# A change to a kernel

A Trainium2 kernel in raw Bass. Each change is traced through the code before it is run; then its result is given, and at the end why.

## The inputs

From the reference program:

~~~python
D_MODEL = 1024
BATCH = 1
SEQ = 256
DEPTH = 1
HEAD_DIM = 64
NSA_HEADS = 8
NSA_GROUPS = 2
NSA_REP = NSA_HEADS // NSA_GROUPS
CMP_BLOCK = 32
CMP_STRIDE = 16
CMP_HIDDEN = 256
SEL_BLOCK = 64
SEL_TOPK = 16
NSA_WINDOW = 512
NSA_QBLOCK = 128
SWA_HEADS = 8
SWA_KV_HEADS = 2
SWA_REP = SWA_HEADS // SWA_KV_HEADS
SWA_WINDOW = 128
SWA_QBLOCK = 128
D_FF = 4 * D_MODEL
NUM_BUCKETS = 32
MAX_DISTANCE = 1024
N_BIAS_HEADS = NSA_HEADS + SWA_HEADS
RMS_EPS = 1e-6
NSA_Q_DIM = NSA_HEADS * HEAD_DIM
NSA_KV_DIM = NSA_GROUPS * HEAD_DIM
SWA_Q_DIM = SWA_HEADS * HEAD_DIM
SWA_KV_DIM = SWA_KV_HEADS * HEAD_DIM
IN_SIZES = (NSA_Q_DIM,) + (NSA_KV_DIM,) * 6 + (3 * NSA_HEADS, SWA_Q_DIM, SWA_KV_DIM, SWA_KV_DIM, D_MODEL, D_MODEL)
IN_DIM = int(sum(IN_SIZES))
IN_OFFSETS = tuple(int(o) for o in np.cumsum(IN_SIZES)[:-1])
EPS = 1e-6
POOL_WINDOWS = (2, 4, 8, 16)
POOL_GROUPS = 4
POOL_WIDTH = D_MODEL // 2
POOL_GROUP_DIM = POOL_WIDTH // POOL_GROUPS
DN_HEADS = 8
CONV_WIDTH = 4
def setup_inputs(seed=0):
    out = dict(first_inputs(seed))
    for name, value in second_inputs(seed + 1).items():
        if name != "x":
            out[name + "_2"] = value
    return out
def setup_inputs(seed=0):
    import zlib
    import numpy as np
    out = dict(_drawn_inputs(seed))
    spreads = {}
    factors = {'attn_sinks': 6.288, 'dn_norm_w_2': 4.043, 'ffn_norm_w_2': 2.957}
    for name, (base, spread) in spreads.items():
        noise = np.random.default_rng([zlib.crc32(name.encode()), seed]).standard_normal(out[name].shape)
        drawn = base * np.exp(spread * noise) if base else spread * noise
        out[name] = jnp.asarray(drawn.astype(out[name].dtype))
    for name, factor in factors.items():
        out[name] = (out[name] * factor).astype(out[name].dtype)
    return out
~~~

## The kernel

This version passes the check below. Parts that the changes do not touch are left out, as marked.

~~~python
import math
from contextlib import ExitStack
import concourse.bass as bass
import numpy as np
from concourse import mybir
P = 128
T = 256
D = 1024
KC = D // P
F32 = mybir.dt.float32
F32R = mybir.dt.float32r
BF16 = mybir.dt.bfloat16
# ... lines 13 to 18 left out
RAW = 4
OPEN = 2
SPLIT = 4
LATE = 73
FIRST_GROUP = 8
# ... lines 24 to 30 stand in the diff
    of = lambda n, first, last: [(n, i) for i in range(first, last)]
    light = of("ga", 0, 8) + of("z", 0, 5) + of("xa", 0, 4) + of("z", 5, 8)
    start, beside = made[0:OPEN] + [("ba", 0)], []
    for i in range(OPEN, len(made)):
# ... lines 35 to 46 left out
class Queue:
    def __init__(self, sem):
        self.sem = sem
        self.items = []
        self.count = 0
# ... lines 52 to 55 left out
    def dma(self, dst, src, sem, value, *after):
        self.items.append((lambda e: e.dma_start(dst, src), after, sem, 16))
# ... lines 58 to 60 left out
        for fn, after, sem_up, up in self.items:
# ... lines 62 to 69 left out
class DmaQueue:
    def __init__(self):
        self.items = []
        self.count = {}
        self.sems = {}
    def __call__(self, dst, src, sem, *after):
        self.items.append((dst, src, sem, after))
# ... lines 77 to 79 left out
    def play(self, eng):
        passed = {}
        for dst, src, sem, after in self.items:
# ... lines 83 to 86 left out
            eng.dma_start(dst, src).then_inc(sem, 16)
# ... lines 88 to 99 left out
class Bank:
    def __init__(self, t):
        self.t = t
        self.free = None
# ... lines 104 to 106 left out
VCOLS = 408
# ... lines 108 to 149 left out
def pack_piece(w, item):
# ... lines 151 to 157 left out
    elif kind == "up":
        rows = np.concatenate([head_cols(0, r) for r in range(4)])
# ... lines 160 to 183 left out
def constants():
# ... lines 185 to 193 left out
    oh = np.zeros((33, 2, 384), np.float32)
# ... lines 195 to 221 left out
    for col, name in ((G_MIX_PRE, "norm_mix_pre"), (G_MIX_POST, "norm_mix_post"), (G_MLP_PRE, "norm_mlp_pre"),
                      (G_MLP_POST, "norm_mlp_post"), (G_MIX2, "mix_norm_w_2"), (G_FFN2, "ffn_norm_w_2")):
        prm[:, col:col + 8] = w[name].reshape(KC, P).T
    for col, name in ((POS_K, "cmp_pos_k"), (POS_V, "cmp_pos_v")):
# ... lines 226 to 244 left out
class Core:
    def __init__(self, nc, ctx):
        self.nc = nc
        self.ctx = ctx
        sem = self.sem
        self.pe = Queue(sem("s_pe"))
        self.act = Queue(sem("s_act"))
        self.dve = Queue(sem("s_dve"))
        self.pool = Queue(sem("s_pool"))
        self.dma = DmaQueue()
        ps = [ctx.enter_context(nc.psum_tensor(f"ps{i}", [P, 1024 if i == 2 else 512], F32)) for i in (0, 1, 2, 4, 5, 6, 7)]
        self.wide = ps[2][:]
        self.banks = [Bank(t) for t in ps[0:2] + [self.wide[:, 0:512], self.wide[:, 512:]] + ps[3:]]
        self.base = -(-nc.sbuf_base // 32) * 32
        self.end = nc.sbuf_usable_end
    def sem(self, name):
        return self.ctx.enter_context(self.nc.semaphore(name))
    def mem(self, name, shape, dtype, at):
        size = int(np.prod(shape[1:])) * (2 if dtype == BF16 else 4)
        assert self.base + at + size <= self.end, (name, self.base + at + size - self.end)
        return self.nc.alloc_sbuf_tensor_at(name, list(shape), dtype, offset=self.base + at)
    def mm(self, out, lhsT, rhs, start, stop, *after):
        return self.pe(lambda e: e.matmul(out, lhsT, rhs, start=start, stop=stop, skip_group_check=True), *after)
    def mms(self, calls, *after):
        def run(e):
            for out, lhsT, rhs, start, stop in calls:
                last = e.matmul(out, lhsT, rhs, start=start, stop=stop, skip_group_check=True)
            return last
        return self.pe(run, *after)
# ... lines 274 to 279 left out
    def fn(self, out, src, func, *after, bias=None, scale=None, accum=None):
        kw = {}
        if bias is not None:
            kw["bias"] = bias
        if scale is not None:
            kw["scale"] = scale
        if accum is not None:
            kw["accum_out"] = accum
        return self.act(lambda e: e.activation(out, src, func, **kw), *after)
    @staticmethod
    def copy(q, out, src, *after):
        return q(lambda e: e.tensor_copy(out, src), *after)
# ... lines 292 to 295 left out
    def tt(q, out, a, b, op, *after):
        return q(lambda e: e.tensor_tensor(out, a, b, op), *after)
# ... lines 298 to 324 left out
class Stream:
    def __init__(self, K, raw_at, split_at, srcs):
        self.K = K
        self.srcs = srcs
        self.raw = K.mem("raw", [P, RAW, D], F32, raw_at)
        self.hi = K.mem("whi", [P, SPLIT, D], F32R, split_at)
        self.lo = K.mem("wlo", [P, SPLIT, D], F32R, split_at + SPLIT * D * 4)
        self.sems = [K.sem(f"s_raw{i}") for i in range(RAW)]
        self.loaded = []
        self.parts = []
        self.used = []
        self.taken = 0
        self.rest = [K.dve]
        self.fewer = None
# ... lines 339 to 345 left out
    def load(self):
# ... lines 347 to 349 left out
        self.loaded.append(self.K.dma(self.raw[:, n % RAW, 0:w], self.srcs[n], self.sems[n % RAW], raw_free))
    def split(self):
        K, n = self.K, len(self.parts)
        w = self.width(n)
        s, old = self.place(n)
        raw, hi, lo = self.raw[:, n % RAW, 0:w], self.hi[:, s, 0:w], self.lo[:, s, 0:w]
        slot_free = self.used[old] if old >= 0 else None
        t_hi = K.fn(hi, raw, ACT.Copy, self.loaded[n], slot_free)
        t_lo = K.tt(self.rest[n % len(self.rest)], lo, raw, hi, ALU.subtract, t_hi)
# ... lines 359 to 367 left out
    def get(self):
# ... lines 369 to 372 left out
        return self.hi[:, s, 0:w], self.lo[:, s, 0:w], self.parts[n]
    def done(self, token):
        self.used.append(token)
def product(K, out, w, x, first, last, free):
# ... lines 377 to 379 left out
    for k in range(n):
        hi, lo, t = x[k]
        token = K.mms([(out, w_hi[k], hi, first and k == 0, False), (out, w_hi[k], lo, False, False)],
                      t, t_hi, free if k == 0 else None)
    token = K.mms([(out, w_lo[k], x[k][0], False, last and k == n - 1) for k in range(n)], t_lo)
    return token
RAW_AT = 0
SPLIT_AT = RAW * D * 4
A_AT = SPLIT_AT + 2 * SPLIT * D * 4
# ... lines 389 to 398 stand in the diff
        self.u_lo = mem("u_lo", [P, KC, T], F32R, A_AT + KC * T * 4)
        at = CST_AT
        self.cst = mem("cst", [P, N_CST], F32, at)
        at += N_CST * 4
        self.prm = mem("prm", [P, N_PRM], F32, at)
        at += N_PRM * 4
        self.ones = mem("ones", [P, P], F32, at)
        at += P * 4
        self.col = mem("col", [P, 2], F32, at)
        self.eps = mem("eps", [P, 1], F32, at + 32)
        self.ident = self.cst[:, C_ID:C_ID + P]
        self.hT = mem("hT", [P, KC, T], F32, WORK)
        s_x = [self.sem(f"s_x{i}") for i in range(4)]
        self.prm_in = self.dma(self.prm[:], ins["prm"], self.sem("s_prm"))
        self.ones_set = self.fill(self.dve, self.ones[:], 1.0)
        self.eps_set = self.fill(self.dve, self.eps[:], EPS)
        wst = ins["wst"]
        srcs = [wst[i, :, 0:WIDTH.get(it[0], D)] for i, it in enumerate(self.order)]
        srcs += [ins["down"][b] for b in range(P)] + [ins["uprow"][b] for b in range(P)]
        self.stream = Stream(self, RAW_AT, SPLIT_AT, srcs)
        self.x_in = []
        self.stream.load()
        for i in range(4):
            self.x_in.append(self.dma(self.hT[:, 2 * i:2 * i + 2, :], ins["xT"][:, 2 * i:2 * i + 2, :], s_x[i]))
        at = WORK + 123520
        self.sq = mem("sq", [P, 4, T], F32, at)
        self.un = mem("un", [P, 4, T], F32, at + 4096)
        self.nrm = [mem(f"nrm{i}", [P, T], F32, at + 8192 + 1024 * i) for i in range(4)]
        self.scale = mem("scale", [P, T], F32, WORK + 141664)
        self.nrm.append(self.scale)
        self.sq_free = [None] * 4
        self.un_free = [None] * 4
        self.ring = self.banks[0:2]
        self.turn = 0
        self.group = 3 * KC
        self.late = []
        self.pace = 1
    def squared(self, k, src, *ready):
        s = 1 + (k - 1) % 3 if k else 0
        return self.fn(self.sq[:, s, :], src, ACT.Square, *ready, self.sq_free[s])
    def square_sum(self, k, squares, bank, adder=None, share=KC - 1):
        s = 1 + (k - 1) % 3 if k else 0
        put = lambda s, start, *after: self.mm(bank.t[:, 0:T], self.ones[:], self.sq[:, s, :], start, k == KC - 1,
                                               self.ones_set, bank.free if start else None, *after)
        if adder is None or k >= share:
            if adder is not None and k == share:
                self.sq_free[0] = put(0, True, self.added)
            self.sq_free[s] = put(s, k == 0, squares)
        elif k == 0:
            self.added = squares
        else:
            self.added = self.sq_free[s] = self.tt(adder, self.sq[:, 0, :], self.sq[:, 0, :], self.sq[:, s, :], ALU.add,
                                                   squares, self.added)
        return self.sq_free[s]
# ... lines 453 to 455 left out
        bank.free = m = self.fn(mean[:], bank.t[:, 0:T], ACT.Identity, summed, self.eps_set, bias=self.eps[:], scale=1.0 / D)
# ... lines 457 to 459 left out
    def ready_table(self, after, out=None, src=None):
        out, src = (self.nrm[1][:, 0:1], self.ones[:, 0:1]) if out is None else (out, src)
# ... lines 462 to 468 left out
        end = self.mms([(bank.t[:, i:i + 1], self.scale[0:1, P * i:P * i + P], self.ones[0:1, 0:1], True, True)
                        for i in range(2)], scaled, bank.free)
        bank.free = self.copy(self.dve, self.col[:], bank.t[:, 0:2], end)
# ... lines 472 to 480 left out
    def gained(self, k, gain, ready, old):
        hi, lo = self.u_hi[:, k, :], self.u_lo[:, k, :]
# ... lines 483 to 488 left out
    def normed_parts(self, k, normed, old):
        hi, lo = self.u_hi[:, k, :], self.u_lo[:, k, :]
# ... lines 491 to 493 left out
        bank = self.ring[self.turn % len(self.ring)]
# ... lines 495 to 499 left out
    def col_piece(self, x):
        bank = self.next_bank()
        hi, lo, t = self.stream.get()
        cut = lambda a: [a[:, P * k:P * k + P] for k in range(KC)]
        end = product(self, bank.t[:, 0:T], (cut(hi), cut(lo), t), x, True, True, bank.free)
# ... lines 505 to 507 left out
        bank = self.next_bank()
        if lead is not None:
            lead(bank)
        hi, lo, (t_hi, t_lo) = self.stream.get()
# ... lines 512 to 526 left out
    def opening(self, n, chunk, between):
        took = [(self.next_bank(), self.stream.get()) for _ in range(n)]
        x = []
        for k in range(KC):
            x.append(chunk(k))
            hi, lo, t = x[k]
# ... lines 533 to 541 left out
        for end in ends:
            self.stream.done(end)
        return x, [(bank, end) for (bank, _), end in zip(took, ends)]
    def first_block(self):
        h_ready, firsts, scaled = self.first_mixer()
        return self.mlp(h_ready, firsts, scaled)
    def first_mixer(self):
        pe, act, dve, pool = self.pe, self.act, self.dve, self.pool
        mem, ins, B, cst, prm, ident = self.mem, self.ins, self.banks, self.cst, self.prm, self.ident
        at = lambda x: WORK + x
# ... lines 552 to 554 left out
        V = mem("V", [P, 2, VCOLS], F32, at(19456))
        sig = [mem(f"sig{i}", [P, KC, T], F32, at(22784 + 8192 * i)) for i in range(2)]
# ... lines 557 to 575 left out
        S, E, ET = ([mem(f"{n}{j}", [P, 384], F32, at(c + 3072 * i + 1536 * j if j < 2 else 135808 + 1536 * i))
                     for j in range(3)] for i, n in enumerate(("S", "E", "ET")))
        tmp = mem("tmp", [P, 2, 512], F32, at(c + 9216))
        oa = mem("oa", [P, 2, 512], F32, at(c + 13312))
        ob = mem("ob", [P, 2, 512], F32, at(c + 17408))
# ... lines 581 to 594 left out
        relb = mem("relb_s", [33, 16], F32, at(c + 1536))
        oh = mem("oh_s", [33, 2, 384], F32, at(8192))
        R = mem("R", [8, 2, 384], F32, at(11264))
# ... lines 598 to 605 stand in the diff
        for n, dst in (("cst", self.cst[:]), ("w2k", w2k[:]), ("w2v", w2v[:])):
            got[n] = self.dma(dst, ins[n], self.sem("s_" + n))
        got["sink"] = self.dma(nsink[:, 0, :], ins["sink"].to_broadcast([P, 8]), self.sem("s_sink"))
        z_in = {}
        def tables(i):
            hs = slice(4 * i, 4 * i + 4)
            z_in[i] = self.dma(Z[:, hs, :], diag[:, hs, :], self.sem(f"s_z{i}"), rows_out)
        self.ring = [B[0], B[1], B[6], B[5]]
# ... lines 614 to 627 stand in the diff
            r_sb = B[2 + s].free = self.fn(R[:, s, :], B[2 + s].t[0:8, 0:384], ACT.Copy, r_ps[s])
        rows_out = act.dma(scratch.rearrange("(s h) m -> h s m", s=2), R[:], self.sem("s_rows"), 16, r_sb)
        scaled = self.rsqrt_mean(B[7], summed, None)
        self.stream.rest = [pool]
# ... lines 632 to 634 left out
        sink_neg = self.ts(dve, nsink[:, 1, :], nsink[:, 0, :], -1.0, None, ALU.mult, None, got["sink"])
        ready = {}
        scale = self.scale
        def compress_input(i):
            bank, end = firsts[i]
            halves = lambda t: t.rearrange("p (t o) -> p o t", o=2)
            for g in range(2):
                rows = slice(64 * g, 64 * g + 64)
                for o in range(2):
                    moved = self.tt(dve, XK[64 * o:64 * o + 64, i, g, :], halves(bank.t[rows, 0:T])[:, o, :],
                                    halves(scale[rows, :])[:, o, :], ALU.mult, end, scaled)
            bank.free = moved
            taps = XK[:, i, :, :].rearrange("p g (n o) -> p o g n", o=8)
            for half in range(2):
                pos = prm[:, (POS_K, POS_V)[i] + 8 * half:(POS_K, POS_V)[i] + 8 * half + 8]
                dst = XP[:, i, 8 * half:8 * half + 8, :].rearrange("p o (g n) -> p o g n", g=2)
                for g in range(2):
                    a = self.tt(dve, dst[:, :, g, :], taps[:, :, g, half:half + 15],
                                pos.unsqueeze(2).to_broadcast([P, 8, 15]), ALU.add, moved, self.prm_in)
# ... lines 654 to 664 left out
        def values():
            ends = [None, None]
            for i in range(4):
                hi, lo, (t_hi, t_lo) = self.stream.get()
# ... lines 669 to 690 left out
        def hidden(i):
# ... lines 692 to 709 left out
            def square():
# ... lines 711 to 739 left out
        self.stream.rest = [pool]
        def rest():
# ... lines 742 to 822 left out
        def compressed():
# ... lines 824 to 827 left out
            src = bank.t[:, 0:128].rearrange("p (i j n) -> p i j n", i=2, j=2)
# ... lines 829 to 876 left out
            for t in range(2):
                end = self.mm(bank.t[:], cT[:, t, :], VB[:], True, True, t_ready, vc_ready, bank.free)
                yield
                dst = oa[:, t, :].rearrange("p (h d) -> p h d", d=64)
                part = tmp[:, t, :].rearrange("p (h d) -> p h d", d=64)
                bank.free = self.tt(dve, part, bank.t[:].rearrange("p (h d) -> p h d", d=64),
                                   cm[:, t, 3, :].unsqueeze(2).to_broadcast([P, 8, 64]), ALU.mult, end, f,
                                   ready["o", 1, 0], ready["o", 1, 4])
                ready["oa", t] = self.tt(dve, dst, dst, part, ALU.add, bank.free)
                yield
        o_parts = [None] * 8
        def turn_out(j, bank):
            src = (oa, ob)[j // 4]
            need = [ready["oa", 0], ready["oa", 1]] if j < 4 else [ready["o", 2, 0], ready["o", 2, 4]]
            end = self.transposes([(bank.t[:, P * i:P * i + P], src[:, i, P * (j % 4):P * (j % 4) + P], ident)
# ... lines 892 to 903 left out
        def attention():
# ... lines 905 to 921 left out
                if steps is None and ("hid", 1) in ready and ("o", 1, 4) in ready:
                    steps = finish_first()
            for _ in steps:
# ... lines 925 to 934 stand in the diff
        def raised(j, i, bank):
            hi, lo, t = self.stream.get()
            for o in range(2):
                cut = lambda a: [a[:, T * k + P * o:T * k + P * o + P] for k in range(4)]
                end = product(self, bank.t[:, T * o:T * o + T], (cut(hi), cut(lo), t), o_parts[4 * j:4 * j + 4], True,
# ... lines 940 to 942 left out
        def gated(j, k, bank, end, old):
            o = k % 2
            dst = yt[0][:, k, :] if j == 0 else yt[1][:, o, :]
            return self.stt(dve, dst, sig[j][:, k, :], 1.0, bank.t[:, T * o:T * o + T], ALU.add, ALU.mult, end,
                            ready["sig", j, k], old)
# ... lines 948 to 974 left out
        for k in range(KC):
            bank, end = firsts[k] if k < OPEN else self.col_piece(y_parts)
            squares = self.squared(k, bank.t[:, 0:T], end)
            bank.free = self.fn(v[:, k, :], bank.t[:, 0:T], ACT.Copy, end)
# ... lines 979 to 983 left out
            summed = self.square_sum(k, squares, B[7], pool)
# ... lines 985 to 989 left out
    def renew(self, v, kept, summed, h_ready, post, gain, x_read):
        B = self.banks
        scaled = self.rsqrt_mean(B[7], summed, None)
        self.stream.rest = [self.pool]
        self.stream.ahead()
        self.stream.rest = [self.dve]
# ... lines 996 to 1014 left out
    def mlp(self, h_ready, begun, scaled):
        dve, B = self.dve, self.banks
        u, firsts = begun
        at = WORK + 8192
# ... lines 1019 to 1034 left out
        def back(f, c, piece):
            hi, lo, t = piece
# ... lines 1037 to 1060 left out
        for c in range(KC):
            for j in range(2):
                end = back(30 + j, c, pieces[j])
            if c % 2:
                for i in (c - 1, c):
                    squares[i] = self.squared(i, out(i), end)
                    if i < share:
                        self.square_sum(i, squares[i], B[7], self.pool, share)
                kept += [self.copy(dve, v[:, i, :], out(i), squares[c]) for i in (c - 1, c)]
# ... lines 1070 to 1072 left out
        for i in range(share, KC):
            summed = self.square_sum(i, squares[i], B[7], self.pool, share)
        self.turn = 0
        return self.renew(v, kept, summed, h_ready, G_MLP_POST, G_MIX2, x_read)
    def second_mixer(self, h_ready, begun, scaled):
        pe, act, dve, pool = self.pe, self.act, self.dve, self.pool
        mem, ins, B, cst, prm, ident = self.mem, self.ins, self.banks, self.cst, self.prm, self.ident
        u, firsts = begun
        scale = self.scale
        at = lambda x: WORK + x
# ... lines 1083 to 1089 left out
        ya_hi = mem("ya_hi", [P, 4, T], F32R, at(c + 16768))
# ... lines 1091 to 1093 left out
        zs = mem("zs", [P, 8, T], F32, at(61824))
        sig = [mem(f"sig2_{j}", [P, KC, T], F32, at(70016 + 8192 * j)) for j in range(2)]
# ... lines 1096 to 1100 left out
        rows = mem("rows", [16, T], F32, at(LANE))
        c = 135808
        tab = {}
        for n, w in (("ba", 32), ("beta", 16), ("x", 16), ("ax", 16), ("e", 16), ("ln", 16), ("sp", 16), ("g", 16),
                     ("gc", 16), ("egc", 16), ("dgl", 8), ("kd", 8), ("bge", 8), ("ss", 32), ("sg", 32), ("s1", 32),
                     ("s2", 32), ("r", 32), ("hb", 16), ("par", 24), ("os", 16), ("o1", 16), ("o2", 16), ("o3", 16), ("of", 16)):
# ... lines 1107 to 1113 stand in the diff
            got[n] = act.dma(dst, src, self.sem("s_" + n), 16, h_ready)
        par = tab["par"]
        got["alog"] = act.dma(par[:, 0:8], ins["alog"].to_broadcast([P, 8]), self.sem("s_alog"), 16, h_ready)
        got["dtb"] = act.dma(par[:, 8:16], ins["dtb"].to_broadcast([P, 8]), self.sem("s_dtb"), 16, h_ready)
        two = lambda n: tab[n][:].rearrange("p (t h) -> p t h", t=2)
        made, ready = {}, {}
        waiting, summed, sqc_free = [], [], [None] * 2
        norms = lambda n: tab[n][:].rearrange("p (h j t) -> p h j t", j=2, t=2)
        def logits():
            hi, lo, t = self.stream.get()
            cut = lambda a: [a[:, 16 * k:16 * k + 16] for k in range(KC)]
            end = product(self, B[7].t[0:16, 0:T], (cut(hi), cut(lo), t), u, True, True, B[7].free)
            self.stream.done(end)
            B[7].free = ready["rows"] = self.tt(dve, rows[:], B[7].t[0:16, 0:T], scale[0:16, :], ALU.mult, end, scaled)
        def turn_logits():
            end = self.transposes([(B[7].t[:, 16 * i:16 * i + 16], rows[:, P * i:P * i + P], ident[0:16, 0:16])
                                   for i in range(2)], ready["rows"], B[7].free)
            B[7].free = ready["ba"] = self.copy(dve, tab["ba"][:], B[7].t[:, 0:32], end)
        left = [0, 1, 2]
        sums_made = lambda g: all(("sum", n, h) in made for n in "kq" for h in DELTA_HEADS[g])
        def lead(bank):
            self.pieces += 1
            summed[:] = [w[0:3] for w in waiting if w[3] < self.pieces - 1]
            waiting[:] = [w for w in waiting if w[3] >= self.pieces - 1]
            for m, (n, h, s) in enumerate(summed):
                sqc_free[s] = self.mms([(bank.t[:, T + 2 * m + i:T + 2 * m + i + 1], sqc[:, s, P * i:P * i + P],
                                         self.ones[:, 0:1], True, True) for i in range(2)], made["sq", n, h], bank.free)
        def piece():
            bank, end = yield from self.col_steps(u, lead)
            for m, (n, h, s) in enumerate(summed):
                made["sum", n, h] = self.copy(dve, norms("ss")[:, h, "kq".index(n), :],
                                              bank.t[:, T + 2 * m:T + 2 * m + 2], end)
            if summed:
                left[:] = [g for g in left if not sums_made(g) or scales(g)]
            del summed[:]
            return bank, end
        def convolve(n, h, bank, end):
# ... lines 1151 to 1167 left out
            def square():
# ... lines 1169 to 1173 left out
            made["tail"] = [silu] + ([square] if n != "v" else [])
        def scales(g):
# ... lines 1176 to 1183 left out
            def newton():
                a = self.tt(dve, part("s1"), part("sg"), part("sg"), ALU.mult, step["g"])
                b = self.stt(dve, part("s2"), part("s1"), -0.5, part("ss"), ALU.mult, ALU.mult, a)
                b = self.stt(dve, part("r"), part("s2"), 1.5, part("sg"), ALU.add, ALU.mult, b)
# ... lines 1188 to 1193 stand in the diff
            a = self.stt(dve, two("ax"), two("x"), -1.0, two("x"), ALU.mult, ALU.max, a)
            b = self.fn(two("e"), two("ax"), ACT.Exp, a, scale=-1.0)
            ea = self.fn(par[:, 16:24], par[:, 0:8], ACT.Exp, got["alog"])
            c = self.fn(two("beta"), bt, ACT.Tanh, ready["ba"], scale=0.5)
            ready["beta"] = self.ts(dve, two("beta"), two("beta"), 0.5, 0.5, ALU.mult, ALU.add, c)
            ready["hb"] = self.ts(dve, two("hb"), two("beta"), 0.5, None, ALU.mult, None, ready["beta"])
            yield
            b = self.fn(two("ln"), two("e"), ACT.Ln, b, bias=1.0)
            b = self.stt(dve, two("sp"), two("x"), 0.0, two("ln"), ALU.max, ALU.add, b)
            ready["g"] = self.stt(dve, two("g"), two("sp"), -1.0, par[:, 16:24].unsqueeze(1).to_broadcast([P, 2, 8]),
                                  ALU.mult, ALU.mult, b, ea)
            yield
# ... lines 1206 to 1220 stand in the diff
            a = self.tt(dve, xp[:, g, 16:], bank.t[:, 0:T], scale[:], ALU.mult, end, pads)
            bank.free = a
            src = xp[:, g, :]
            for n in range(g + 1):
                w = 1 << n
                dst = win[:, n % 2, :]
                a = self.tt(pool, dst[:, 16:], src[:, 16:], src[:, 16 - w:16 + T - w], ALU.add, a, pads,
                            ready.get("pl_done"))
                src = dst
            a = self.tt(pool, pl[:, g, :], src[:, 16:], share[:, g, :], ALU.mult, a, got["share"])
            ready["pl_done"] = ready["pooled", g] = self.tt(pool, pl[:, g, :], pl[:, g, :], xp[:, g, 16:], ALU.subtract,
# ... lines 1232 to 1234 left out
        def pool_map():
            hi, lo, (t_hi, t_lo) = self.stream.get()
            for g in range(4):
# ... lines 1238 to 1240 left out
                end = self.mms([(o, hi[:, w], pl_hi[:, g, :], True, False), (o, hi[:, w], pl_lo[:, g, :], False, False),
                                (o, lo[:, w], pl_hi[:, g, :], False, True)], t_hi, t_lo, ready["pl", g], bank.free)
                factor = prm[:, POOL_SCALE + g:POOL_SCALE + g + 1]
                ready["ya", g] = bank.free = self.split_times(ya_hi[:, g, :], ya_lo[:, g, :], o, factor, end)
# ... lines 1245 to 1247 left out
        def pool_up(i):
            bank = self.next_bank()
            hi, lo, (t_hi, t_lo) = self.stream.get()
            for o in range(2):
# ... lines 1252 to 1254 left out
                for g in range(4):
                    calls += [(dst, hi[:, w[g]], ya_hi[:, g, :], g == 0, False), (dst, hi[:, w[g]], ya_lo[:, g, :], False,
                                                                                False)]
                calls += [(dst, lo[:, w[g]], ya_hi[:, g, :], False, g == 3) for g in range(4)]
                while calls:
                    end = self.mms(calls[:self.group], t_hi, t_lo, [ready["ya", g] for g in range(4)], bank.free)
# ... lines 1261 to 1264 left out
            for k in (2 * i, 2 * i + 1):
                bank.free = ready["y0", k] = self.stt(dve, y0[:, k, :], sig[0][:, k, :], 1.0,
# ... lines 1267 to 1307 left out
        self.group = GROUPS[2]
# ... lines 1309 to 1311 left out
        self.stream.rest = [pool]
# ... lines 1313 to 1329 left out
        self.stream.rest = [pool]
        def rest():
# ... lines 1332 to 1334 left out
            while d_parts[5] is None:
# ... lines 1336 to 1349 left out
        def dn_chunk(k, pieces):
            d_hi, d_lo, t = d_parts[k]
            c = slice(P * k, P * k + P)
# ... lines 1353 to 1359 stand in the diff
            for name, off, w in (("L", 0, 256), ("u", 0, 256), ("C", 256, 256), ("VN", 256, 128), ("spare", 512, 256),
                                 ("XY", 768, 512), ("DT", 768, 256), ("D", 1024, 256), ("Z", 1280, 256),
                                 ("diff", 1280, 256), ("wT", 1280, 128), ("S", 1408, 128), ("kbeg", 1536, 128),
# ... lines 1363 to 1366 left out
        spread = lambda ap: ap.unsqueeze(2).to_broadcast([P, 2, P])
        def delta(h, lane):
            t, (p0, p1) = lane
            kT, qT, vT = (qkv[n][:, h, :] for n in "kqv")
            tk = [slice(P * i, P * i + P) for i in range(2)]
            q2 = lambda bank, i: bank.t[:, P * i:P * i + P]
            pair = lambda bank, i: bank.t[:, T * i:T * i + T].rearrange("p (t f) -> p t f", t=2)
# ... lines 1374 to 1382 stand in the diff
            dt = self.tt(dve, t["DT"][:], t["diff"][:], upp, ALU.min, a)
            eb = self.fn(t["EB"][:, 0, :], q2(p0, 1), ACT.Exp, a, t.get("free"))
            p0.free = eb
# ... lines 1386 to 1388 left out
            end = self.mms([(q2(p1, i), kT[:, tk[i]], kT[:, tk[i]], True, True) for i in range(2)]
                           + [(q2(p1, 2 + i), kT[:, tk[i]], qT[:, tk[i]], True, True) for i in range(2)],
                           kn, made["q", h], p1.free)
            for i in range(2):
                l = self.stt(dve, t["L"][:, i, :], q2(p1, i), col("beta", i, h), t["D"][:, i, :], ALU.mult, ALU.mult,
                             end, d, beta)
# ... lines 1395 to 1398 left out
            c_ready = self.tt(pool, t["C"][:], t["L"][:], level(0), ALU.mult, l, got["blocks"])
            yield
            turned = self.transposes([(q2(p0, i), kT[:, tk[i]], ident) for i in range(2)]
                                     + [(q2(p0, 2 + i), vT[:, tk[i]], ident) for i in range(2)], made["v", h], p0.free)
            kdec = self.fn(t["kdec"][:, 0, :], q2(p0, 0), ACT.Copy, turned, kd, scale=tab["kd"][:, h:h + 1])
            kbeg = self.fn(t["kbeg"][:, 0, :], q2(p0, 1), ACT.Copy, bge, scale=tab["bge"][:, h:h + 1])
            for i in range(2):
                vb = self.fn(t["vb"][:, i, :], q2(p0, 2 + i), ACT.Copy, hb, scale=col("hb", i, h))
            p0.free = vb
            Y, X = t["XY"][:, 0:2, :], t["XY"][:, 2:4, :]
            yield
            end = self.transposes([(q2(p1, i), t["C"][:, i, :], ident) for i in range(2)], c_ready, p1.free)
            x = self.tt(dve, X, both(ident), t["C"][:], ALU.subtract, c_ready)
            p1.free = y = self.tt(dve, Y, both(ident), pair(p1, 0), ALU.subtract, end, at_ready)
            yield
            for n in range(1, LEVELS):
                end = self.mms([(q2(p0, i), t["L"][:, i, :], Y[:, i, :], True, True) for i in range(2)], l, y, p0.free)
                if n > 1:
                    turned = self.transposes([(q2(p1, 2 + i), Y[:, i, :], ident) for i in range(2)], y, p1.free)
                    p1.free = x = self.fn(X, pair(p1, 1), ACT.Copy, turned)
                z = p0.free = self.tt(dve, t["Z"][:], pair(p0, 0), level(n), ALU.mult, end, got["blocks"])
                yield
                end = self.mms([(q2(p1, i), X[:, i, :], t["Z"][:, i, :], True, True) for i in range(2)], z, x, p1.free)
                p1.free = y = self.tt(dve, Y, Y, pair(p1, 0), ALU.subtract, end)
                yield
            end = self.mms([(q2(p0, i), Y[:, i, :], t["vb"][:, i, :], True, True) for i in range(2)]
                           + [(q2(p0, 2), t["kbeg"][:, 0, :], Y[:, 1, :], True, True)], y, vb, kbeg, p0.free)
            uu = self.fn(t["u"][:], pair(p0, 0), ACT.Copy, end)
            w = p0.free = self.fn(t["wT"][:, 0, :], q2(p0, 2), ACT.Copy, end)
# ... lines 1428 to 1465 left out
        d_hi = mem("d_hi", [P, 8, T], F32R, at(8192))
# ... lines 1467 to 1469 left out
        d_parts, on_free, od_free = [None] * 8, [None] * 2, [None] * 2
        def out_norm(hs):
            part = lambda n: two(n)[:, :, hs.start:hs.stop]
            rq = norms("r")[:, hs.start:hs.stop, 1, :].rearrange("p h t -> p t h")
            a = self.tt(dve, part("o1"), rq, rq, ALU.mult, [ready["rqk", g] for g in range(3) if DELTA_HEADS[g].start in hs])
# ... lines 1475 to 1480 left out
            for h in hs:
                s = h % 2
                ready["on", h] = [self.fn(on[:, s, i, :], oraw[:, i, h, :], ACT.Copy, ready["o", h], f, on_free[s],
                                          scale=two("of")[:, i, h:h + 1]) for i in range(2)]
# ... lines 1485 to 1488 left out
        def turn_out(h):
            s, bank = h % 2, B[6 + h % 2]
            end = self.transposes([(bank.t[:, P * i:P * i + P], on[:, s, i, :], ident) for i in range(2)], ready["on", h],
                                  bank.free)
            on_free[s] = end
            bank.free = a = self.stt(dve, od[:, s, :], bank.t[:, 0:T], prm[:, DN_W:DN_W + 1], zs[:, h, :], ALU.mult,
                                     ALU.mult, end, ready["z", h], od_free[s])
            t = self.split(d_hi[:, h, :], d_lo[:, h, :], od[:, s, :], a)
            od_free[s] = t
            d_parts[h] = (d_hi[:, h, :], d_lo[:, h, :], t)
        def branch():
# ... lines 1500 to 1507 left out
                        next(early, None)
            ready["heads"] = True
            for _ in early:
# ... lines 1511 to 1519 stand in the diff
        self.stream.rest = [dve, pool]
        for k in (6, 7):
            ends = dn_chunk(k, begun)
        for end in ends:
            self.stream.done(end)
        for k in range(KC):
            o = k % 2
            bank, end = (begun[k][0], ends[k]) if k < len(begun) else self.col_piece(d_parts)
            bank.free = a = self.stt(dve, yt[:, o, :], sig[1][:, k, :], 1.0, bank.t[:, 0:T], ALU.add, ALU.mult, end,
                                     ready["sig", 1, k], y_free[o])
# ... lines 1530 to 1537 left out
        self.stream.rest = [dve]
        for k in range(KC):
# ... lines 1540 to 1542 left out
            bank.free = self.tt(dve, self.hT[:, k, :], self.hT[:, k, :], bank.t[:, 0:T], ALU.add, end, h_ready[k])
            h.append(bank.free)
            if k == KC - 1:
                self.keep(0, h)
            for j in [k - 1] * (k > 0) + [k] * (k == KC - 1):
# ... lines 1548 to 1554 stand in the diff
        return self.banks[4 + i + 2 * f]
    def keep(self, f, h):
        for i in range(2):
            bank = self.sums(i, f)
            kept = self.mms([(bank.t[:, P * j:P * j + P], self.hT[:, 4 * f + j, P * i:P * i + P], self.ident, j == 0,
                              False) for j in range(4)], h[4 * f:4 * f + 4], bank.free)
        return kept
    def experts(self, h_ready, summed, x_read, kept):
        pe, act, dve, pool = self.pe, self.act, self.dve, self.pool
        mem, ins, B, cst, prm, ident = self.mem, self.ins, self.banks, self.cst, self.prm, self.ident
        scaled = self.rsqrt_mean(B[3], summed, None)
        at = lambda x: WORK + x
# ... lines 1567 to 1584 left out
        assert c + 26624 + 128 <= 131072, c
# ... lines 1586 to 1592 left out
        both = mem("both", [P, P, 4], F32, CST_AT + 512)
# ... lines 1594 to 1596 left out
        got = {"iota": act.dma(iota[:], ins["iota"].to_broadcast([P, P]), self.sem("s_iota"), 16),
               "keys": act.dma(keys[:], ins["keys"], self.sem("s_keys"), 16, h_ready)}
# ... lines 1599 to 1613 left out
        ready = {}
# ... lines 1615 to 1731 left out
        def ones(out, n, j, *after):
# ... lines 1733 to 1748 left out
        def gates(n):
# ... lines 1750 to 1753 left out
            src = wide.t.rearrange("p (t q b) -> p q b t", t=4, q=2)
# ... lines 1755 to 1787 left out
        self.stream.rest = [pool]
# ... lines 1789 to 1818 left out
        self.stream.rest = [dve]
# ... lines 1820 to 1838 left out
        for b in range(P - 2):
            if b == P - 8:
                w_in = act.dma(fnw[:], ins["fnw"].to_broadcast([P, D]), self.sem("s_fnw"), 16, w_ready[b])
# ... lines 1842 to 1852 left out
        for i in range(2):
# ... lines 1854 to 1867 left out
            else:
                out = [scaled(dve, 0), self.fn(fin[:, i, halves[1]], fin[:, i, halves[1]], ACT.Copy, r, m[1], scale=k(6))]
# ... lines 1870 to 1877 left out
def alternate(a, b):
    live = [a, b]
    while live:
# ... lines 1881 to 1889 stand in the diff
        K.play()
def kernel(**inputs):
    import concourse.bacc as _bacc
    from concourse.bass_utils import run_bass_kernel_spmd as _run
    arrays = pack({k: np.asarray(v) for k, v in inputs.items()})
    nc = _bacc.Bacc("TRN2", target_bir_lowering=False, num_devices=1)
    ins = {k: nc.dram_tensor(f"in_{k}_dram", a.shape, mybir.dt.from_np(a.dtype), kind="ExternalInput").ap()
           for k, a in arrays.items()}
    out = nc.dram_tensor("out_0_dram", (1, T, D), F32, kind="ExternalOutput").ap()
    build(nc, ins, out)
    r = _run(nc, [{f"in_{k}_dram": a for k, a in arrays.items()}], core_ids=[0])
    return r.results[0]["out_0_dram"]
~~~

## The check

Each version is built for the chip and then run in the instruction-level simulator with its race detector on. The run must end, and the outputs must be finite and agree with the reference within bounds. A version can fail by a data race, a semaphore race, a deadlock, NaN or inf, wrong values, a read of memory that it has not written, or a refusal by the build. The simulator fills memory that was never written with NaN and refuses most reads of bytes that still belong to an earlier tile.

## Change 1, to the kernel above

~~~diff
--- before.py
+++ after.py
@@ -24,7 +24,7 @@
 STAGGER = 9
 EARLY = 2
 LAST_GROUPS = (24, 12, 4, 5)
-GROUPS = (24, 16, 10, 5)
+GROUPS = (24, 13, 10, 5)
 DELTA_HEADS = (range(0, 3), range(3, 6), range(6, 8))
 def second_order():
     made = [(n, h) for hs in DELTA_HEADS for n in "kqv" for h in hs]
@@ -389,10 +389,9 @@
 CST_AT = A_AT + 2 * KC * T * 4
 WORK = CST_AT + 4608
 class Net(Core):
-    def __init__(self, nc, ctx, ins, out, probe):
+    def __init__(self, nc, ctx, ins, out):
         super().__init__(nc, ctx)
         self.ins, self.out = ins, out
-        self.show = probe or (lambda K, name, ap, *tokens: None)
         mem = self.mem
         plan, self.order = piece_plan()
         self.u_hi = mem("u_hi", [P, KC, T], F32R, A_AT)
@@ -598,8 +597,6 @@
         got = {n: act.dma(dst, ins[n], self.sem("s_" + n), 16) for n, dst in (("oh", oh[:]), ("relb", relb[0:32, :]))}
         self.ready_table(None)
         one_row = self.fn(relb[32:33, :], self.ones[32:33, 0:16], ACT.Copy, self.ones_set)
-        r_ps = [self.mm(B[2 + s].t[0:8, 0:384], relb[:, 8 * s:8 * s + 8], oh[:, s, :], True, True, one_row, got["relb"],
-                        got["oh"]) for s in range(2)]
         scratch = self.nc.dram_tensor("bias_rows", (16, 384), F32, kind="Internal").ap()
         diag = bass.AP(tensor=scratch.tensor, offset=0, ap=[[1, P], [384, 16], [1, T]])
         self.stream.fetch()
@@ -614,14 +611,18 @@
         u = []
         for k in range(KC):
             if k == 0:
+                self.stream.rest = [pool]
                 self.stream.split()
+                self.stream.rest = [dve]
             u.append(self.gained(k, G_MIX_PRE, self.x_in[k // 2], None))
         firsts = [self.col_piece(u)]
+        r_ps = [self.mm(B[2 + s].t[0:8, 0:384], relb[:, 8 * s:8 * s + 8], oh[:, s, :], True, True, one_row, got["relb"],
+                        got["oh"]) for s in range(2)]
         self.stream.split()
         firsts.append(self.col_piece(u))
         for k in range(KC):
             square = self.squared(k, self.hT[:, k, :], self.x_in[k // 2])
-            summed = self.square_sum(k, square, B[7], pool)
+            summed = self.square_sum(k, square, B[7], pool, 5)
             if k in (3, 7):
                 self.stream.split()
         for s in range(2):
@@ -925,10 +926,6 @@
                 yield
         alternate(attention(), rest())
         self.stream.rest = [dve]
-        self.show(self, "oa", oa[:], ready["oa", 0], ready["oa", 1])
-        self.show(self, "ob", ob[:], ready["o", 2, 0], ready["o", 2, 4])
-        self.show(self, "V", V[:], ready["v", 1])
-        self.show(self, "sig0", sig[0][:], ready["sig", 0, 7])
         yt = [mem("yt0", [P, KC, T], F32, at(47360)), mem("yt1", [P, 2, T], F32, at(55552))]
         ysum = mem("ysum", [P, 2, T], F32, at(57600))
         done = {}
@@ -1107,7 +1104,10 @@
             tab[n] = mem("tab_" + n, [P, w], F32, at(c))
             c += 4 * w
         zt = mem("zt", [P, 2, T], F32, at(c))
-        assert c + 2048 <= 141664
+        c += 2048
+        gc_rows = mem("gc_rows", [64, T], F32R, at(c))
+        pick = mem("pick", [64, 8], F32R, at(c + 1024))
+        assert c + 1056 <= 141664
         got = {}
         for n, dst in (("blocks", blocks[:]), ("share", share[:].rearrange("p g t -> p (g t)"))):
             src = ins[n] if n == "blocks" else ins[n].to_broadcast([P, 4 * T])
@@ -1188,6 +1188,7 @@
                 ready["rqk", g] = self.ts(dve, rq, rq, float(P) ** -0.5, None, ALU.mult, None, b)
             self.late += [guess, newton]
         def decays():
+            ready["pick"] = self.tt(pool, pick[:], ident[0:64, 0:8], ident[0:64, 32:40], ALU.add)
             bt, av = two("ba")[:, :, 0:8], two("ba")[:, :, 8:16]
             a = self.tt(dve, two("x"), av, par[:, 8:16].unsqueeze(1).to_broadcast([P, 2, 8]), ALU.add, ready["ba"],
                         got["dtb"])
@@ -1206,15 +1207,22 @@
         tri = cst[:, C_TRI:C_TRI + P]
         def decay_sums():
             end = self.mms([(B[7].t[:, 8 * i:8 * i + 8], tri, two("g")[:, i, :], True, True) for i in range(2)]
-                           + [(B[7].t[:, 16:24], self.ones[:], two("g")[:, 0, :], True, True)], ready["g"], B[7].free)
+                           + [(B[7].t[:, 16:24], self.ones[:], two("g")[:, 0, :], True, True)]
+                           + [(B[7].t[0:8, T + P * i:T + P * i + P], two("g")[:, i, :], tri, True, True)
+                              for i in range(2)], ready["g"], B[7].free)
             ready["gc"] = self.copy(dve, tab["gc"][:], B[7].t[:, 0:16], end)
             a = self.tt(dve, tab["dgl"][:], B[7].t[:, 16:24], tab["gc"][:, 0:8], ALU.subtract, ready["gc"])
-            B[7].free = a
+            src = B[7].t[0:8, T:512]
+            hi = self.copy(dve, gc_rows[0:8, :], src, a, blank)
+            lo = self.tt(dve, gc_rows[32:40, :], src, gc_rows[0:8, :], ALU.subtract, hi)
+            B[7].free = lo
+            ready["rows"] = [hi, lo, ready["pick"]]
             ready["kd"] = self.fn(tab["kd"][:], tab["dgl"][:], ACT.Exp, a)
             b = self.fn(tab["egc"][:], tab["gc"][:], ACT.Exp, ready["gc"])
             ready["bge"] = self.tt(dve, tab["bge"][:], two("beta")[:, 1, :], two("egc")[:, 1, :], ALU.mult, b,
                                    ready["beta"])
         col = lambda n, tile, h: two(n)[:, tile, h:h + 1]
+        blank = self.tt(pool, gc_rows[:], cst[0:64, 0:T], cst[0:64, 0:T], ALU.subtract, h_ready)
         pads = [self.fill(pool, xp[:, :, 0:16], 0.0, h_ready), self.fill(pool, win[:, :, 0:16], 0.0, h_ready)]
         def pooled(g):
             bank, end = yield from piece()
@@ -1353,7 +1361,7 @@
             return [self.mms([(bank.t[:, 0:T], hi[:, c], d_hi, k == 0, False), (bank.t[:, 0:T], hi[:, c], d_lo, False, False),
                               (bank.t[:, 0:T], lo[:, c], d_hi, False, k == KC - 1)], t, list(parts),
                              bank.free if k == 0 else None) for bank, (hi, lo, parts) in pieces]
-        g, gc, beta, kd, bge, hb = (ready[n] for n in ("g", "gc", "beta", "kd", "bge", "hb"))
+        rows, gc, beta, kd, bge, hb = (ready[n] for n in ("rows", "gc", "beta", "kd", "bge", "hb"))
         def lane(n):
             c = LANE + lane_size * n
             t = {}
@@ -1374,9 +1382,9 @@
             both = lambda a: a.unsqueeze(1).to_broadcast([P, 2, P])
             low, upp = both(cst[:, C_LOW:C_LOW + P]), both(cst[:, C_UPP:C_UPP + P])
             rqk = ready["rqk", [h in hs for hs in DELTA_HEADS].index(True)]
-            end = self.mms([(q2(p0, i), col("g", i, h).to_broadcast([P, P]), tri, True, True) for i in range(2)]
+            end = self.mms([(p0.t[:, 0:T], pick[:, h:h + 1].to_broadcast([64, P]), gc_rows[:], True, True)]
                            + [(q2(p0, 2 + i), norms("r")[:, h, 0, i:i + 1].to_broadcast([P, P]), ident, True, True)
-                              for i in range(2)], g, rqk, p0.free)
+                              for i in range(2)], rows, rqk, p0.free)
             kn = self.tt(dve, kT, kT, p0.t[:, T:512], ALU.mult, end, made["k", h])
             a = self.tt(dve, t["diff"][:], pair(p0, 0), spread(two("gc")[:, :, h]), ALU.subtract, end, gc, t.get("free"))
             d = self.tt(dve, t["D"][:], t["diff"][:], low, ALU.max, a)
@@ -1511,9 +1519,6 @@
                 yield
             yield from out_norm(range(6, 8))
         alternate(branch(), rest())
-        self.show(self, "zs", zs[:], ready["z", 7])
-        self.show(self, "ya", ya_hi[:], ready["ya", 3])
-        self.show(self, "d", d_hi[:], [x[2] for x in d_parts])
         yt = mem("yt2", [P, 2, T], F32, at(LANE))
         ysum = mem("ysum2", [P, 2, T], F32, at(LANE + 4096))
         y_parts, y_free = [], [[ready["ssq", 6], ready["ssq", 7]]] * 2
@@ -1548,7 +1553,6 @@
                 summed = self.square_sum(j, self.squared(j, self.hT[:, j, :], h[j]), B[3], pool)
             if k == 1:
                 self.ready_table(scaled)
-        self.show(self, "h3", self.hT[:], h)
         kept = self.keep(1, h)
         return h, summed, end, kept
     def sums(self, i, f):
@@ -1881,9 +1885,9 @@
         for g in list(live):
             if next(g, live) is live:
                 live.remove(g)
-def build(nc, ins, out, probe=None):
+def build(nc, ins, out):
     with ExitStack() as ctx:
-        K = Net(nc, ctx, ins, out, probe)
+        K = Net(nc, ctx, ins, out)
         state = K.first_block()
         state = K.second_mixer(*state)
         K.experts(*state)
~~~

### Trace

1. The hunks, in order.
 - `GROUPS[1]` goes from 16 to 13 (matmul chunk length).
 - `probe` and every `self.show` call go.
 - `r_ps` (banks `B[2]`, `B[3]`, reading `relb`, `oh`) moves after the first `col_piece`.
 - The first `split` sends its lo part to `pool`. The first-mixer `square_sum` gets `share=5` (slots of `sq`, bank `B[7]`).
 - New SBUF `gc_rows` [64, 256] and `pick` [64, 8], both F32R, behind `zt`.
 - `decays` writes `pick`. `decay_sums` adds two matmuls into `B[7]` columns 256 to 511, plus two DVE writes to `gc_rows`; `ready["rows"]` gets a new value. `blank` zeroes `gc_rows`.
 - `dn_chunk`'s neighbour unpacks `rows` instead of `g`. `delta` replaces two fp32 matmuls on `g` by one on `pick` and `gc_rows`.

2. `GROUPS[1]`. The visible consumer form is `while calls: end = self.mms(calls[:self.group], ...)`. A slice of 13 from a list takes what is left at the end, so no divisibility is needed; 24, 10 and 5 are already used. The start and stop flags travel inside each call. Only the interleaving moves; the setting line for index 1 is left out. The `show` lines with no probe were lambdas returning None, with no waits attached.

3. Moved `r_ps`. Do its banks collide with a ring bank? The ring then is `[B[0], B[1], B[6], B[5]]`, and `r_ps` uses 2 and 3, so no. Its waits `one_row, got["relb"], got["oh"]` are carried along. Its readers, `self.fn(R[:, s, :], B[2 + s].t[0:8, 0:384], ACT.Copy, r_ps[s])`, come later in the code. Could a later writer reuse `oh` or `relb` bytes while relying only on `firsts[0]`'s end token, which now precedes `r_ps`? `compress_input` writes `XK` after `end, scaled`. `scaled` depends on `summed`, a PE matmul issued after `r_ps`, and the Trainium skill's TensorE page says matmuls complete in program order. That closes it.

4. First split on Pool. `K.tt(self.rest[n % len(self.rest)], lo, raw, hi, ALU.subtract, t_hi)` with a one-element list picks pool. Inputs are SBUF, and the consumer waits on `t_lo` in `product`. Pool writes F32R lo parts in other places through `self.stream.rest = [pool]`. It is the same subtract that Pool runs there, and it has no PSUM operand, so it is legal for GpSimd.

5. `share=5`, by hand.
 - k=0: slot 0, `self.added = squares`.
 - k=1,2,3: slots 1,2,3; pool adds into slot 0, each waiting for its square and the previous `added`.
 - k=4: slot 1; `squared` waits `sq_free[1]`, the k=1 add.
 - k=5: slot 2. `put(0, True, self.added)` opens the group with start, then `put(2, False, squares)`.
 - k=6: slot 3, freed by the k=3 add. k=7: slot 1, freed by the k=4 add; stop is set.
 
 Sum: squares 0 to 4 plus 5, 6, 7. Every square counts once, with exactly one `start` in `B[7]`. No other matmul to `B[7]` is printed in between. Values hold.

6. Space. The tab widths: 32+7·16=144; 16+16+8+8+8=56, giving 200; 5·32=160, giving 360; 16+24+5·16=120, giving 480. 480·4=1920 bytes, so `zt` is at 137728. `gc_rows` is at 139776, `pick` at 140800, ending at 140832. The assert gives 140832 <= 141664, where `scale` starts. `nrm` ends at 135808, so the new tiles are clear of it. They overlie `ET2`, at 138880 to 140416, of the first mixer.

7. `blank`: `self.tt(pool, gc_rows[:], cst[0:64, 0:T], cst[0:64, 0:T], ALU.subtract, h_ready)`. `h_ready` comes from the MLP, after all first-mixer readers of that region. The difference is zero if the table is finite; the constants that fill it are left out, but the kernel takes min and max against its masks and multiplies by its identity. All 64 rows are thus written before any matmul reads them, including rows 8 to 31 and 40 to 63.

8. `pick` has no wait of its own: `self.tt(pool, pick[:], ident[0:64, 0:8], ident[0:64, 32:40], ALU.add)`. Can it run over an older tile? It sits inside `decays`, a generator, so it is issued when stepped; `blank` and `pads` are issued on the same Pool queue as the setup runs and carry `h_ready`. Pool's sequence therefore has met that wait already, provided the stepping is after the setup; the start line is left out. Content: row h and row 32+h hold 1 in column h, others 0.

9. `decay_sums`. Old: lhsT `tri`, rhs `g`, giving out[n,h] = sum tri[k,n] g[k,h]. New: lhsT `g` tile [128, 8], rhs `tri` [128, 128], giving out[h,n], the same sums turned, in partitions 0 to 7, columns 256 to 383 and 384 to 511. Every call is start and stop alone, so clearing bits in one bank spoils nothing. `hi` copies on DVE after `a, blank`. `lo` subtracts `gc_rows[0:8]` from PSUM, waits `hi`, and writes partitions 32 to 39. One PSUM input, one SBUF input, both starting at partition 0; the output starting at 32 is a legal quadrant start. `B[7].free = lo` follows the chain gc, a, hi, lo, so the bank is not reused early.

10. Does the key `"rows"` clash? `logits` sets `ready["rows"]` and `turn_logits` reads it as a wait when called. `decay_sums` needs `ready["g"]`, which comes through `ready["ba"]` from `turn_logits`, so the overwrite is later. The unpack `ready[n] for n in ("rows", "gc", ...)` also needs `gc`, set in the same function; hence it sees the new list.

11. `delta`. lhsT `pick[:, h:h + 1].to_broadcast([64, P])`, rhs `gc_rows[:]`: out [128, 256], with each row equal to gc_rows[h] + gc_rows[32+h], that is hi plus lo. The old pair gave, per tile i, the sums of `g` over `tri` on every partition: the same [t, n] layout for `pair(p0, 0)`. 256 columns fit half a bank; both operands are F32R, written as such. A broadcast stationary operand was used there with fp32. Splitting in hi and lo keeps the precision that one rounding would lose. The waits `rows` cover hi, lo and pick, and hi covers `blank`. The following `r` matmuls use columns 256 to 511 with their own start, with no open group beside them.

12. Weighing. No step leaves a fault on the printed lines. The riskiest new access is the read of all 64 rows of `gc_rows` by the PE, closed by `blank` through `hi = self.copy(dve, gc_rows[0:8, :], src, a, blank)` and by `ready["rows"]`. Next comes `pick` without a wait, resting on Pool's earlier `h_ready` wait. The broadcast F32R weight remains a small doubt at the build. The forecast is a pass.

Verdict before the run: it passes the check (chance of passing: 83 in 100).

### Result

The version passed the check.

## Why change 1 passed

A near version failed with a data race:

~~~text
PsumBankConflict: PSUM bank conflict (core 0): Activation READ(ps7) and the earlier DVE READ(ps7) both use PSUM bank 7, partitions 0-31, and nothing orders them: the earlier instruction is DVE instruction #530 and engine Activation is only synchronized with DVE instructions through #528.
Prior Instruction I-17538 : DVE TensorTensor wait:S[s_dve]>=481 out=[dt.float32@tab_dgl_159_set:[[8, 128], [1, 8]]] in=[dt.float32@ps7_set+16:[[512, 128], [1, 8]], dt.float32@tab_gc_157_set:[[16, 128], [1, 8]]] op=AluOpType.subtract  update:S[s_dve]++1
[cut]
~~~

From that version to this one (the hunks that bear on the fault; 6 others are left out):

~~~diff
--- before.py
+++ after.py
@@ -1219,7 +1214,7 @@
             a = self.tt(dve, tab["dgl"][:], B[7].t[:, 16:24], tab["gc"][:, 0:8], ALU.subtract, ready["gc"])
             src = B[7].t[0:8, T:512]
-            hi = self.fn(gc_rows[0:8, :], src, ACT.Copy, end, blank)
+            hi = self.copy(dve, gc_rows[0:8, :], src, a, blank)
             lo = self.tt(dve, gc_rows[32:40, :], src, gc_rows[0:8, :], ALU.subtract, hi)
-            B[7].free = [a, lo]
+            B[7].free = lo
             ready["rows"] = [hi, lo, ready["pick"]]
             ready["kd"] = self.fn(tab["kd"][:], tab["dgl"][:], ACT.Exp, a)
~~~

The easiest place to break is bank `B[7]` in `decay_sums`. After one group of PE matmuls the bank is read four times: for `gc`, for `a`, for `hi` and for `lo`. The skill's PSUM page says two different engines on one bank and 32-partition quadrant collide, reads against reads included, even at other columns; the message states the same rule.

The near version put the high part on the Activation engine: `hi = self.fn(gc_rows[0:8, :], src, ACT.Copy, end, blank)`. Its waits name the PE token and Pool's `blank`, but no DVE token of this group. The message names the pair: Activation READ(ps7) against DVE #530, whose operands `tab_dgl` and `ps7_set+16` identify the subtract for `a`. Activation was synchronized with DVE only through #528.

In the passing version `hi = self.copy(dve, gc_rows[0:8, :], src, a, blank)` puts that read on DVE and makes it wait on `a`. The tokens chain: `a` waits on `ready["gc"]`, `hi` on `a`, `lo` on `hi`. Hence `B[7].free = lo` covers every read. The Activation work that follows reads only `tab["dgl"]` and `tab["gc"]`, in SBUF.

On a chip. No chip run of this version is shown, and a pass in the simulator leaves that open.

The trace in hindsight. The forecast was right. Step 9 decided it with "the chain gc, a, hi, lo". It used the chain to close reuse of the bank and did not name the hazard the near version shows, a second engine reading bank 7 beside DVE; step 12 ranked `gc_rows` rows first instead. One detail of step 6 is false: of the two new tiles only `gc_rows` overlies `ET2`, since `pick` starts at 140800, past the end of `ET2` at 140416; nothing in the forecast rested on it. The sums of step 6 recount: 480 words, 1920 bytes, `zt` at 137728, end at 140832.

Steps 2, 7 and 8 rested partly on left-out lines: where `GROUPS[1]` is set, what fills `cst`, and where `decays` is started. The pass settles, for the simulator, the doubts over the broadcast F32R weight, the unwaited `pick` and the finiteness of the `cst` columns.

To carry over. When a change adds readers to a PSUM bank, list every reader with its engine; where two engines touch the same bank and quadrant, look for a token that orders them, even if both only read and the columns differ.
